# A change to a kernel

A Trainium2 kernel in raw Bass. Each change is traced through the code before it is run; then its result is given, and at the end why.

## The inputs

From the reference program:

~~~python
D_MODEL = 1024
BATCH = 1
SEQ = 256
DEPTH = 1
RET_HEADS = 4
RET_DK = 256
RET_DV = 512
RET_CHUNK = 128
RET_QK_W = RET_HEADS * RET_DK
RET_V_W = RET_HEADS * RET_DV
ATT_GROUPS = ((128, 1), (512, 4), (2048, 16))
N_ATT_GROUPS = len(ATT_GROUPS)
ATT_HEADS_PER_GROUP = 4
ATT_HEAD_DIM = 128
ATT_GROUP_W = ATT_HEADS_PER_GROUP * ATT_HEAD_DIM
N_ATT_HEADS = N_ATT_GROUPS * ATT_HEADS_PER_GROUP
REL_BUCKETS = 32
REL_MAX_DIST = 2048
D_FF = 4 * D_MODEL
N_BRANCHES = 2
RMS_EPS = 1e-6
GN_EPS = 1e-5
ROPE_BASE = 10000.0
IN_SIZES = ([RET_QK_W, RET_QK_W, RET_V_W, RET_V_W]
            + [ATT_GROUP_W] * (3 * N_ATT_GROUPS)
            + [D_MODEL] * N_BRANCHES)
IN_COLS = sum(IN_SIZES)
IN_OFFSETS = [sum(IN_SIZES[:i + 1]) for i in range(len(IN_SIZES) - 1)]
DEPTH_2 = 2
MLA_HEADS = 8
MLA_NOPE = 64
MLA_ROPE = 32
MLA_V = 64
MLA_Q_RANK = 256
MLA_KV_RANK = 128
Q_BLOCK = 128
POS_MAX_OFFSET = 4096
MLSTM_HEADS = 4
MLSTM_DH = 64
MLSTM_CHUNK = 64
M_INIT = -1e30
TOP_K = 2
def setup_inputs(seed=0):
    out = dict(first_inputs(seed))
    for name, value in second_inputs(seed + 1).items():
        if name != "x":
            out[name + "_2"] = value
    return out
def setup_inputs(seed=0):
    import zlib
    import numpy as np
    out = dict(_drawn_inputs(seed))
    spreads = {}
    factors = {'norm1_g': 3.435,
     'ret_gn_g': 5.767,
     'ret_gn_b': 5.675,
     'norm2_g': 2.747,
     'mla_q_norm_2': 8.0,
     'mla_kv_norm_2': 8.0,
     'mlstm_norm_2': 8.0,
     'ssd_conv_b_2': 8.0,
     'ssd_d_2': 8.0,
     'ssd_norm_2': 6.902,
     'router_group_b_2': 8.0,
     'router_expert_b_2': 7.161}
    for name, (base, spread) in spreads.items():
        noise = np.random.default_rng([zlib.crc32(name.encode()), seed]).standard_normal(out[name].shape)
        drawn = base * np.exp(spread * noise) if base else spread * noise
        out[name] = __import__('jax').numpy.asarray(drawn.astype(out[name].dtype))
    for name, factor in factors.items():
        out[name] = (out[name] * factor).astype(out[name].dtype)
    return out
~~~

## The kernel

This version passes the check below. Parts that the changes do not touch are left out, as marked.

~~~python
from contextlib import ExitStack
import concourse.bass as bass
import numpy as np
from concourse import mybir
F32 = mybir.dt.float32
F32R = mybir.dt.float32r
I32 = mybir.dt.int32
ALU = mybir.AluOpType
ACT = mybir.ActivationFunctionType
AX = mybir.AxisListType
P = 128
S = 256
TOK = S // P
D = 1024
KC = D // P
NT = 512
RH, RDK, RDV = 4, 256, 512
GROUPS = ((128, 1), (512, 4), (2048, 16))
AH, ADH = 4, 128
N_AH = len(GROUPS) * AH
BUCKETS, MAX_DIST = 32, 2048
FF_TILES = 4096 // NT
# ... lines 23 to 30 left out
EXPERTS, EGROUPS, EPG = 16, 4, 4
# ... lines 32 to 38 left out
PIECE = 2
UP = 4
N_RET_IN = 12
N_ATT_IN = 9
N_GATE = 4
U_RET_IN = 0
U_ATT_FIRST = U_RET_IN + N_RET_IN * UP
# ... lines 46 to 53 left out
N_ADA = len(ADA_ORDER)
U_MIX = 16 * 6
QUARTERS = 4
QC = KC // QUARTERS
# ... lines 58 to 64 stand in the diff
def hidden_hi(e, q):
    return 4 * (e - 1) + 2 * q + 2
def hidden_read(e, q):
    return 6 * (e - 1) + 3 * q + 1
# ... lines 69 to 73 left out
PRE = 3
# ... lines 75 to 85 left out
ORDER = (1, 0, 2, 3)
# ... lines 87 to 89 left out
E_PIECES = 6 // PIECE
# ... lines 91 to 122 left out
ROUTER = KC * (EGROUPS + EXPERTS)
ROW2 = {}
_at = 0
for _n, _w in (("ln1_g", D), ("ln1_b", D), ("ln2_g", D), ("ln2_b", D), ("q_norm", 256), ("kv_norm", 128),
# ... lines 127 to 131 left out
LN_ROWS = 4 * D
# ... lines 133 to 141 left out
def head_at(p, after):
    q = p - after
    g, h = q // PER_GROUP, q % PER_GROUP // 2
    return g * AH + h if q >= 0 and q % 2 == 0 and g < len(GROUPS) and h < AH else None
def first_unit(j, u):
    return U_RET_IN + PRE * u + j
def ret_tile_end(j):
    return first_unit(j, UP - 1) + 1 if j < PRE else U_RET_IN + (j + 1) * UP
def of_dve(n):
    return sum(k < n for k in DVE_LO)
# ... lines 152 to 155 left out
def program(nc, A):
    ctx = ExitStack()
    with ctx:
# ... lines 159 to 162 left out
        def sem(name):
            return ctx.enter_context(nc.semaphore(name))
# ... lines 165 to 172 left out
        x_sb = sb("x_sb", [P, TOK, D])
        mod = sb("mod", [P, 6 * D])
        ident = sb("ident", [P, P])
        with nc.sbuf_tensor("arena", [P, 20480], F32) as arena:
# ... lines 177 to 179 left out
        sm = sb("sm", [P, 896])
        pos_i = sb("pos_i", [P, TOK], I32)
        og_i = sb("og_i", [P, EGROUPS + 1], I32)
        G = pb("G", [P, 2, NT])
        AC = pb("AC", [P, 4, NT])
        T = pb("T", [P, 2, NT])
        AC_tok = AC[:, :, :].rearrange("p (t c) n -> p t (c n)", t=TOK)
# ... lines 187 to 194 stand in the diff
        ident_loaded = sem("ident_loaded")
        cst_loaded = sem("cst_loaded")
        pos_loaded = sem("pos_loaded")
        lo_ready = sem("lo_ready")
# ... lines 199 to 215 left out
        c_ready = sem("c_ready")
# ... lines 217 to 219 left out
        bias_stored = sem("bias_stored")
# ... lines 221 to 228 left out
        rel_loaded = [sem("rel_loaded%d" % g) for g in range(len(GROUPS))]
# ... lines 230 to 281 left out
        scale_sum = sem("scale_sum")
# ... lines 283 to 339 left out
        sinR = arena[:, 20224:20480].rearrange("p (t n) -> p t n", t=TOK)
        quarter_home = [w_raw[:, a:a + PIECE, :].rearrange("p u n -> p (u n)") for a in (4, 6)]
        quarter_home += [arena[:, a:a + PIECE * UNIT] for a in (12288, 14336, 7680, 9728, 1536, 3584)]
# ... lines 343 to 349 stand in the diff
        tab = sm[0:BUCKETS + 1, 480:480 + N_AH]
        row_banks = [AC[0:AH, 1 + g, :] for g in range(len(GROUPS))]
        bias_vec = arena[0:AH, 6144:7680].rearrange("p (g n) -> p g n", g=len(GROUPS))
        h_sb = arena[:, 3072:5120].rearrange("p (t n) -> p t n", t=TOK)
# ... lines 354 to 360 stand in the diff
            return aqkT[j // 3 % 2][:, 4 * (j % 3):4 * (j % 3) + 4, :].rearrange("p (b x) s -> p b (x s)", b=2)
        rel = [W[:, 0:1536], mod[:, 0:1536], arena[:, 18432:19968]]
        rel = [r.rearrange("p (h n) -> p h n", h=AH) for r in rel]
        a_e = arena[:, 9 * 1024:9 * 1024 + 768].rearrange("p (b n) -> p b n", b=2)
        a_eT = [W[:, 1536:1920], mod[:, 1536:1920]]
# ... lines 366 to 385 left out
        row2 = {n: mod[:, a:b] for n, (a, b) in ROW2.items()}
        V2 = mod[:, ROWS2 + 8:ROWS2 + 8 + 1024].rearrange("p (t n) -> p t n", t=TOK)
# ... lines 388 to 415 left out
        xk_hi, xk_lo = [arena_r[:, a:a + TOK * D].rearrange("p (t n) -> p t n", t=TOK) for a in (10240, 10240 + TOK * D)]
# ... lines 417 to 437 left out
        SP = sm[:, 708:740].rearrange("p (t n) -> p t n", t=TOK)
# ... lines 439 to 460 left out
        def spans(d):
            return ((0, 0, S), (1, P, S)) if d == 0 else ((0, 0, P), (1, 0, S))
        def done(n):
# ... lines 464 to 471 stand in the diff
            def piece(at, s):
                src = A["w_stream"][at] if isinstance(at, int) else A["w_stream"][bass.ds(at, 1), :, :].rearrange("o p n -> p (o n)")
                sp.dma_start(w_raw[:, s * PIECE:(s + 1) * PIECE, :].rearrange("p u n -> p (u n)"), src).then_inc(raw_landed[s], 16)
            def lows_done(n):
                if n <= U_JOINED:
                    sp.wait_ge(lo_ready, n - of_dve(n))
                    if of_dve(n):
                        sp.wait_ge(lo_dve, of_dve(n))
# ... lines 480 to 493 stand in the diff
            def quarter(q):
                for h in range(2):
                    sp.dma_start(quarter_home[2 * q + h], A["w_stream"][2 * q + h]).then_inc(quarter_landed[2 * (q % 2) + h], 16)
            first_units(0)
            first_units(1)
            quarter(1)
            sp.wait_ge(ada_used, KC // 2)
            piece(2 * n_ring + 2, 2)
            quarter(2)
            lows_done(PIECE)
            piece(3 * n_ring, 0)
            sp.wait_ge(ada_used, 2 * KC)
            quarter(3)
            lows_done(2 * PIECE)
            piece(3 * n_ring + 1, 1)
            sp.dma_start(arena[:, 19968:20480], A["const1"][:, 1536:2048]).then_inc(cst_loaded, 16)
            sp.wait_ge(ada_used, KC)
            piece(3 * n_ring - 1, n_ring - 1)
            sp.dma_start(inv_row, A["inv_freq"].partition_broadcast(P)).then_inc(pos_loaded, 16)
            sp.dma_start(pos_i[:, :], A["pos_col"]).then_inc(pos_loaded, 16)
            for r in range(1, U_MIX // (RAW - PIECE)):
                for s in range(2 if r == 1 else 0, n_ring):
                    if s == n_ring - 1:
                        sp.wait_ge(ada_used, ADA_FIRST + PIECE * r)
# ... lines 518 to 520 left out
                if r == 2:
                    sp.dma_start(arena[:, 18432:19968], A["const1"][:, 0:1536]).then_inc(decay_loaded, 16)
            for s in range(n_ring):
                if s == n_ring - 1:
                    sp.wait_ge(ada_used, ADA_FIRST + (N_ADA - 2) * KC)
                else:
                    sp.wait_ge(lo_ready, U_MIX - (RAW - PIECE) + PIECE * (s + 1))
                piece((U_MIX // RAW + N_ADA) * n_ring + s, s)
            with sp.Fori(U_MIX // RAW + 1, U_LAYERS // RAW) as i:
                for s in range(n_ring):
                    sp.wait_ge(lo_ready, i * RAW + PIECE * (s + 1) - RAW)
                    piece(i * n_ring + (N_ADA * n_ring + s), s)
            def expert_piece(at, s):
                src = A["w_expert"][bass.ds(at, 1), :, :].rearrange("o p n -> p (o n)")
                sp.dma_start(w_raw[:, s * PIECE:(s + 1) * PIECE, :].rearrange("p u n -> p (u n)"), src).then_inc(raw_landed[s], 16)
            for l in range(LAYERS):
                n = l * L_UNITS + U_LAYERS
                with sp.Fori(0, L_MOE // RAW) as i:
                    for s in range(n_ring):
                        sp.wait_ge(lo_ready, i * RAW + n + (PIECE * (s + 1) - RAW))
                        piece(i * n_ring + l * (L_MOE // PIECE) + (U_LAYERS // PIECE + N_ADA * n_ring + s), s)
                def row_of(at):
                    return sp.value_load(og_i[0:1, at:at + 1], min_val=0, max_val=(EGROUPS - 1) * EPG * E_PIECES)
                def first_units(at):
                    for u, done_sem in enumerate((unit_landed, raw_landed[0])):
                        src = A["w_expert"][bass.ds(at, 1), :, u * UNIT:(u + 1) * UNIT].rearrange("o p n -> p (o n)")
                        sp.dma_start(w_raw[:, u, :], src).then_inc(done_sem, 16)
                sp.wait_ge(og_ready, 2 * l + 1)
                row = {DOUBLE: row_of(EGROUPS)}
                p = 0
                for v in range(-1, VISITS):
                    for u, j in ([(v + 1, 0), (v + 1, 1)] if v + 1 < VISITS else []) + ([(v, 2)] if v >= 0 else []):
                        if u == 1 and j == 0:
                            sp.wait_ge(og_ready, 2 * l + 2)
                        if ORDER[u % EPG] not in row:
                            row[ORDER[u % EPG]] = row_of(ORDER[u % EPG])
                        sp.wait_ge(lo_ready, n + (L_MOE + PIECE * (p + 1) - RAW))
                        at = row[ORDER[u % EPG]] + (l * (EXPERTS * E_PIECES) + u // EPG * E_PIECES + j)
                        if p == 0:
                            first_units(at)
                        else:
                            expert_piece(at, p % n_ring)
                        p += 1
            for t in range(TOK):
                for b in range(HALVES):
                    cols = slice(b * NT, (b + 1) * NT)
                    sp.wait_ge(x_ready, HALVES * (LAYERS * TOK + t) + b + 1)
                    sp.dma_start(A["out"][0, t * P:(t + 1) * P, cols], x_sb[:, t, cols]).then_inc(out_stored, 16)
            sp.wait_ge(out_stored, 16 * TOK * HALVES)
        @block.gpsimd
        def _(pool):
            pool.memset(mod[:, 2 * D:], 0.0).then_inc(mod_cleared_b, 1)
            def lo(n, k, width):
                raw = raw_slot(n + k) if isinstance(n, int) else k % RAW
                pool.wait_ge(hi_ready, n + (k + 1))
                for a in range(0, UNIT, width):
                    cols = slice(a, a + width)
                    i = pool.tensor_tensor(w_lo[:, k % SLOTS, cols], w_raw[:, raw, cols],
                                           w_hi[:, k % SLOTS, cols].bitcast(F32), ALU.subtract)
# ... lines 580 to 584 left out
            for g in range(len(GROUPS)):
                pool.tensor_copy(onehot_r[:, g, :], onehot[:, g, :]).then_inc(onehot_round, 1)
            for k in range(U_MIX):
                if k not in DVE_LO:
# ... lines 589 to 619 left out
        def _(act):
            def hi(n, k):
# ... lines 622 to 625 left out
                act.wait_ge(raw_landed[raw // PIECE], landed)
# ... lines 627 to 655 left out
            def square(at, t, c):
                act.wait_ge(res_ready, at + HALVES * t + c + 1)
                act.activation(h_sb[:, t, c * NT:(c + 1) * NT], x_sb[:, t, c * NT:(c + 1) * NT], ACT.Square,
# ... lines 659 to 675 left out
            def mod_rows(i):
                act.wait_ge(mod_sum, i - 1)
                v = ADA_ORDER[i]
                act.activation(mod[:, v * D:(v + 1) * D].rearrange("p (b n) -> p b n", b=2), G[:, :, :], ACT.Copy).then_inc(mod_out, 1)
            act.dma_start(onehot, A["onehot"]).then_inc(bias_in_loaded, 16)
            act.dma_start(tab[0:BUCKETS, :], A["rel_bias"]).then_inc(bias_in_loaded, 16)
            act.wait_ge(mod_cleared_b, 1)
            act.dma_start(mod[0:1, 2 * D:], A["b_ada"][:, 2 * D:]).then_inc(ada_b2_loaded, 16)
            act.wait_ge(c_loaded, 16)
            act.activation(csil, ccol, ACT.Silu).then_inc(c_ready, 1)
# ... lines 686 to 693 left out
            def turned_quarter(q):
                act.wait_ge(h_turned, q + 1)
                act.activation(xT_hi[:, QC * q:QC * (q + 1), :], h_full.rearrange("p (c n) -> p c n", n=S), ACT.Copy).then_inc(t_hi, 1)
            his(U_RET_IN, U_RET_IN + 1)
            turned_quarter(0)
            his(U_RET_IN + 1, U_RET_IN + 2)
            for g in range(len(GROUPS)):
                act.wait_ge(bias_row, g + 1)
                act.activation(bias_vec[:, g, :], row_banks[g], ACT.Copy).then_inc(bias_rows_out, 1)
            his(U_RET_IN + 2, U_RET_IN + PRE + 2)
            for q in range(1, QUARTERS):
# ... lines 705 to 713 stand in the diff
                def turned(q, tk):
                    act.wait_ge(rqk_ready, 2 * q + tk + 1)
                    act.activation(qkT[:, 4 * q:4 * (q + 1), tk * P:(tk + 1) * P],
                                   T[:, tk, :].rearrange("p (c n) -> p c n", n=P), ACT.Copy).then_inc(rqk_out, 1)
                last = U_RET_IN + UP * (j + 2)
                his(U_RET_IN + max(UP * (j + 1) + early, PRE * UP - 1), last - 1)
                if len(copies) > TOK:
                    for q, tk in copies[:TOK]:
# ... lines 722 to 727 stand in the diff
                for q, tk in copies[-TOK:]:
                    turned(q, tk)
                if 6 <= j < 6 + RH:
                    h = j - 6
                    act.wait_ge(ro_ready, h + 1)
                    act.activation(tile(h), AC[:, 2:4, :], ACT.Copy).then_inc(ro_out, 1)
                    his(U_RET_IN + UP * (j + 2), U_RET_IN + UP * (j + 2) + 1)
                    root(R_GN + h, sm[:, 32 + 2 * h:34 + 2 * h])
                if 8 <= j < N_RET_IN:
# ... lines 737 to 743 stand in the diff
                    return
                flat = A["rel_scratch"].rearrange("h p n -> h (p n)")[g * AH:(g + 1) * AH, :]
                for t, (c0, n) in enumerate(((0, P), (P, S))):
                    a = S - 1 - t * P
# ... lines 748 to 751 left out
            for p in range(-UP, N_POS):
# ... lines 753 to 764 left out
                if k is not None:
                    g, h = k // AH, k % AH
# ... lines 767 to 769 left out
                    if k == N_AH - 1:
# ... lines 771 to 777 left out
            act.wait_ge(ao_ready, N_AH)
            act.dma_start(norm2_row, A["norm2_g"].partition_broadcast(P)).then_inc(norm2_loaded, 16)
# ... lines 780 to 796 left out
            act.dma_start(arena[:, 17024:17664], A["const2"]).then_inc(cst2_loaded, 16)
            act.dma_start(sel, A["row_select"]).then_inc(cst2_loaded, 16)
            act.dma_start(slot_iota, A["slot_iota"].partition_broadcast(P)).then_inc(cst2_loaded, 16)
            act.wait_ge(h_ready, 2 * HALVES * TOK)
            act.dma_start(row2["ln2_g"], A["norm_f_g"].partition_broadcast(P)).then_inc(normf_loaded, 16)
            act.dma_start(mod[:, LN_ROWS:ROWS2], A["rows2"][0, LN_ROWS:ROWS2].partition_broadcast(P)).then_inc(rows_loaded, 16)
            act.dma_start(cvw, A["conv_col"][0]).then_inc(rows_loaded, 16)
# ... lines 804 to 819 left out
            act.activation(alpha_i[:, :], ident[:, :], ACT.Copy, scale=ALPHA)
# ... lines 821 to 828 left out
            for l in range(LAYERS):
# ... lines 830 to 845 left out
                act.dma_start(mod[:, 0:LN_ROWS], A["rows2"][l, 0:LN_ROWS].partition_broadcast(P))\
# ... lines 847 to 890 left out
                for p in range(N_POS2 + 1):
# ... lines 892 to 928 left out
                    if p == 8:
                        act.wait_ge(unit_used, n + done(L_REST + 2 * UP))
                        act.activation(P2[:, :, 3 * NT:4 * NT], AC[:, 0:2, :], ACT.Copy).then_inc(g_free, 1)
# ... lines 932 to 997 left out
                def gathered(q):
                    act.wait_ge(t_ready, t + (LT_MOE + q + 1))
                    for c in (2 * q, 2 * q + 1):
                        cols = AC[:, q, c % 2 * S:(c % 2 + 1) * S]
# ... lines 1002 to 1004 left out
                def first_hi():
# ... lines 1006 to 1008 left out
                    for w, done_sem in ((slice(0, NT), half_hi), (slice(NT, UNIT), hi_ready)):
# ... lines 1010 to 1021 left out
                act.dma_start(cvw, A["conv_col"][l + 1]).then_inc(rows_loaded, 16)
# ... lines 1023 to 1070 left out
        def _(pe):
# ... lines 1072 to 1119 left out
            def keep_busy(out, count):
                for k in range(count):
                    pe.matmul(out[:, 0:P], ident[:, :], ident[:, :], start=True, stop=True)
            def turn_x(n, t, src, ready, at, busy=(0, 0)):
                for b in range(2):
# ... lines 1125 to 1127 left out
                    pe.wait_ge(ready, at + b + 1)
# ... lines 1129 to 1147 left out
            def down_step(n, k, c, y, t, banks, first, last, y_hi=yT_hi, y_lo=yT_lo):
# ... lines 1149 to 1151 left out
                for j in banks:
                    w = slice(j * NT, (j + 1) * NT)
                    i = mm3(AC[:, 2 * t + j, :], y_hi[:, y, t * P:(t + 1) * P], y_lo[:, y, t * P:(t + 1) * P],
                            w_hi[:, s, w], w_lo[:, s, w], first, last)
                return i
            def down(n, k, nch, first, last, c0=0, y_hi=yT_hi, y_lo=yT_lo):
                for c in range(nch):
                    for t in range(TOK):
                        i = down_step(n, k, c, c0 + c, t, (0, 1), first and c == 0, last and c == nch - 1, y_hi, y_lo)
# ... lines 1161 to 1187 left out
            def turn(n, src, nch):
                for t in range(TOK):
                    if not (isinstance(n, int) and n < TOK):
                        pe.wait_ge(t_lo, n + t - 1)
                    for c in range(nch):
                        i = pe.transpose(T[:, t, c * P:(c + 1) * P], src[:, t, c * P:(c + 1) * P], ident[:, :])
# ... lines 1194 to 1212 left out
            def hidden_up(e):
                for u in range(UP):
# ... lines 1215 to 1222 left out
                    for c in range(KC):
                        w = slice(c * P, (c + 1) * P)
# ... lines 1225 to 1228 left out
            def bias_rows_of(g):
                pe.wait_ge(onehot_round, g + 1)
                for half_tab in (tab_hi, tab_lo):
                    i = pe.matmul(row_banks[g], half_tab[:, g * AH:(g + 1) * AH], onehot_r[:, g, :],
                                  start=half_tab is tab_hi, stop=half_tab is tab_lo)
                i.then_inc(bias_row, 1)
            def mod_sums(i):
# ... lines 1236 to 1239 left out
                for b in range(2):
                    k = pe.matmul(G[:, b, :], ones_col.to_broadcast([P, P]), mod[:, v * D + b * NT:v * D + (b + 1) * NT], start=True, stop=True)
                k.then_inc(mod_sum, 1)
            def quarter_turn(q):
                for i in range(QC):
                    for t in range(TOK):
                        c = QC * q + i
                        o = pe.transpose(turn_bank(q)[:, i * S + t * P:i * S + (t + 1) * P], xs[:, t, c * P:(c + 1) * P], ident[:, :])
                o.then_inc(t_ready, 1)
            def quarter_sums(q):
                pe.wait_ge(ada_summed, q + 1)
                for i in range(2 * QC):
                    o = pe.matmul(sum_cols(q)[:, i:i + 1], mod1[:, q, i * P:(i + 1) * P], ones_col, start=True, stop=True)
# ... lines 1253 to 1262 stand in the diff
                    pe.wait_ge(rope_done, j + 1)
                    if n >= 2:
                        pe.wait_ge(rqk_out, n - 1)
                    for c in range(4):
                        i = pe.transpose(T[:, tk, c * P:(c + 1) * P], tile(j)[:, tk, c * P:(c + 1) * P], ident[:, :])
# ... lines 1268 to 1285 left out
            pre_banks = (G, AC[:, 0:2, :], AC[:, 2:4, :])
            for u in range(QUARTERS):
                pe.wait_ge(t_lo, T_H1 + u + 1)
                for j in range(PRE):
# ... lines 1290 to 1303 stand in the diff
            for j in range(PRE - 1, N_RET_IN):
                if j >= PRE:
                    if j < 10:
                        pe.wait_ge(g_free, G_CREDIT + (j - 1 if j != 4 else 2))
                    else:
                        pe.wait_ge(rg_gated, j - 9)
                    up(0, U_RET_IN + j * UP, (G, AC)[j % 2])
# ... lines 1311 to 1329 left out
            def att_scores(k):
                h, qk = k % AH, aqkT[k // AH % 2]
                pe.wait_ge(g_free, G_CREDIT + M_ATT_IN + 3 * (k // AH) + 2)
                if k >= 1:
                    pe.wait_ge(as_out, k)
                pe.matmul(AC[:, 2, 0:P], qk[:, h, 0:P], qk[:, AH + h, 0:P], start=True, stop=True)
                pe.matmul(AC[:, 2, P:384], qk[:, h, P:S], qk[:, AH + h, :], start=True, stop=True).then_inc(as_ready, 1)
            def att_turn(k):
# ... lines 1338 to 1341 left out
                for c in range(3):
                    i = pe.transpose(T[:, b, c * P:(c + 1) * P], a_e[:, b, c * P:(c + 1) * P], ident[:, :])
                i.then_inc(aeT_ready, 1)
            def att_values(k):
                b, v = k % 2, tile(3 * (k // AH) + 2)[:, :, k % AH * ADH:(k % AH + 1) * ADH]
                pe.wait_ge(g_free, G_CREDIT + M_ATT_IN + 3 * (k // AH) + 3)
# ... lines 1348 to 1370 left out
            pe.wait_ge(ao_out, N_AH)
# ... lines 1372 to 1384 left out
            keep_busy(T[:, 0, :], 15)
# ... lines 1386 to 1403 left out
            for l in range(LAYERS):
# ... lines 1405 to 1627 left out
                def router_biases(c0, c1):
                    raw = raw_slot(n + L_ROUTER)
                    pe.wait_ge(raw_landed[raw // PIECE], (raw_round(n + L_ROUTER) + 1) * 16)
                    for c in range(c0, c1):
                        at = ROUTER + KC + c
# ... lines 1633 to 1748 left out
                for i_t in range(2):
                    for t in range(TOK):
                        pe.transpose(T[:, 1, i_t * S + t * P:i_t * S + (t + 1) * P], hot[:, t, i_t * P:(i_t + 1) * P].bitcast(F32), ident[:, :])
# ... lines 1752 to 1765 left out
                def add_rows(t, c):
                    if l == LAYERS - 1:
                        pe.matmul(AC[:, 2 * t + c, :], alpha_i[:, :], x_sb[:, t, c * NT:(c + 1) * NT], start=False, stop=False)
# ... lines 1769 to 1774 left out
                for j in range(2):
                    for c in range(2):
# ... lines 1777 to 1779 left out
                        w = slice(j * NT, (j + 1) * NT)
# ... lines 1781 to 1794 left out
        def _(dve):
            dep = dve.drain
            def lo(n, dst_hi, dst_lo, c0, nch):
                for t in range(TOK):
                    dve.wait_ge(t_hi, n + t + 1)
                    s = slice(t * P, (t + 1) * P)
# ... lines 1801 to 1805 left out
            def lo_x_half(n, t, b):
                dve.wait_ge(t_hi, n + b + 1)
                chunks, s = slice(4 * b, 4 * b + 4), slice(t * P, (t + 1) * P)
# ... lines 1809 to 1816 left out
            def rstd(n, ap, scale, eps, meanwhile=None):
                dep()
                dve.tensor_scalar(ap, ap, scale, eps, ALU.mult, ALU.add).then_inc(var_ready, 1)
                if meanwhile:
                    meanwhile()
                dve.wait_ge(std_ready, n + 1)
                dve.reciprocal(ap, ap)
                dep()
            def half(c):
                return slice(c * NT, (c + 1) * NT)
# ... lines 1827 to 1833 left out
            def rms_var(at, t):
                dve.wait_ge(sumsq_ready, at + HALVES * (t + 1))
                dve.tensor_tensor(var[t], ssq[:, HALVES * t:HALVES * t + 1], ssq[:, HALVES * t + 1:HALVES * t + 2], ALU.add)
                dep()
                dve.tensor_scalar(var[t], var[t], 1.0 / D, 1e-6, ALU.mult, ALU.add).then_inc(var_ready, 1)
# ... lines 1839 to 1842 left out
            def wide(row, t=TOK):
                return row.unsqueeze(1).to_broadcast([P, t, row.shape[1]])
# ... lines 1845 to 1847 left out
            def norm_scale(sc, A1, g_loaded):
                dve.wait_ge(g_loaded, 16)
                dve.scalar_tensor_tensor(A1, mod[:, sc * D:(sc + 1) * D], 1.0, A1, ALU.add, ALU.mult)
# ... lines 1851 to 1853 left out
            def shifted(t, c, sh, src):
                dve.tensor_tensor(h_sb[:, t, half(c)], src, mod[:, sh * D + c * NT:sh * D + (c + 1) * NT], ALU.add).then_inc(h_ready, 1)
            def dve_lo(i):
# ... lines 1857 to 1869 stand in the diff
                m = mod[:, v * D:(v + 1) * D]
                for s in range(s0, s1):
                    q = (i * KC + s) // PIECE - 2 * (RAW // PIECE)
                    raw = RAW - PIECE + s % PIECE
                    dve.wait_ge(raw_landed[raw // PIECE], 16 * (q + 2))
                    dve.scalar_tensor_tensor(m, w_raw[:, raw, :], csil[:, s:s + 1], m, ALU.mult, ALU.add).then_inc(ada_used, 1)
# ... lines 1876 to 1882 stand in the diff
            for k in range(4):
                dve.memset(wt4[:, k:k + 1], 4.0 - k)
                dve.memset(tie[:, k:k + 1], 3.0 - k)
# ... lines 1886 to 1888 left out
            dep()
            dve.wait_ge(bias_in_loaded, 32)
            dve.tensor_copy(tab_hi, tab)
# ... lines 1892 to 1925 stand in the diff
                dve.wait_ge(unit_used, done(ret_tile_end(j)))
                x = tile(j).rearrange("p t (h x n) -> p t h x n", h=2, x=2)
                raw = (G, AC[:, 0:2, :], AC[:, 2:4, :], AC[:, 0:2, :])[j].rearrange("p t (h x n) -> p t h x n", h=2, x=2)
# ... lines 1929 to 1931 left out
                c, s = [r.unsqueeze(2).to_broadcast([P, TOK, 2, P]) for r in (cosR, sinR)]
# ... lines 1933 to 1940 left out
            def ret_in_tile(j):
                read_tile(tile(j), (G, AC)[j % 2], done(U_RET_IN + (j + 1) * UP))
# ... lines 1943 to 1947 left out
            def group_norm(h):
                o, cols = tile(h), slice(h * RDV, (h + 1) * RDV)
# ... lines 1950 to 1959 left out
                rstd(R_GN + h, sd, 1.0, 1e-5)
# ... lines 1961 to 1964 left out
                dve.tensor_tensor(o, o, wide(mod[:, cols]), ALU.mult)
                dep()
                dve.tensor_tensor(o, o, wide(W[:, cols]), ALU.add)
# ... lines 1968 to 1982 left out
            ret_in_tile(4)
            ret_in_tile(5)
            dve.wait_ge(decay_loaded, 16)
# ... lines 1986 to 1992 stand in the diff
            ret_in_tile(7)
            ada_piece(5)
            group_norm(1)
# ... lines 1996 to 2008 left out
            dve.memset(sm[:, 893:894], 0.0).then_inc(lo_ready, len(DVE_LO))
# ... lines 2010 to 2021 left out
            for p in range(-UP, N_POS):
# ... lines 2023 to 2031 left out
                if k is not None:
                    g, h = k // AH, k % AH
# ... lines 2034 to 2052 left out
            dve.tensor_tensor(adiff.rearrange("p (g n) -> p g n", g=3), amx.rearrange("p (g n) -> p g n", g=3),
                              aM.unsqueeze(1).to_broadcast([P, 3, 8]), ALU.subtract).then_inc(lse_diff, 1)
# ... lines 2055 to 2061 left out
            dve.tensor_tensor(afac.rearrange("p (g n) -> p g n", g=3), afac.rearrange("p (g n) -> p g n", g=3),
                              aD.unsqueeze(1).to_broadcast([P, 3, 8]), ALU.mult)
            dep()
            dve.wait_ge(ao_out, N_AH)
            for g in range(3):
                for h in range(AH):
                    for t in range(TOK):
                        k = (g * AH + h) * 2 + t
# ... lines 2070 to 2169 left out
            def normed(n, t, g, b, out_sem, meanwhile=None, src=x_sb):
# ... lines 2171 to 2223 left out
            for l in range(LAYERS):
# ... lines 2225 to 2270 left out
                rope(qh[:, :, :, NOPE:NOPE + hr], qh[:, :, :, NOPE + hr:QD], t1, t2,
                     *[v.unsqueeze(2).to_broadcast([P, TOK, MH, hr]) for v in (cosM, sinM)]).then_inc(q_ready, 1)
# ... lines 2273 to 2279 left out
                dve.tensor_copy(KF.rearrange("p t (h d) -> p t h d", d=QD)[:, :, :, NOPE:QD],
                                kr.unsqueeze(2).to_broadcast([P, TOK, MH, ROPE])).then_inc(kv_ready, 1)
# ... lines 2282 to 2322 left out
                def mla_out(h):
# ... lines 2324 to 2326 left out
                    dve.tensor_tensor(HB[:, :, h * MV:(h + 1) * MV], AC[:, 3, 0:2 * MV].rearrange("p (t n) -> p t n", t=TOK),
                                      mrden[:, 2 * h:2 * h + 2].unsqueeze(2).to_broadcast([P, TOK, MV]), ALU.mult).then_inc(mo_out, 1)
# ... lines 2329 to 2428 left out
                dve.wait_ge(raw_landed[raw // PIECE], (raw_round(n + L_ROUTER) + 1) * 16)
                dve.tensor_copy(sm[:, 336:336 + 2 * KC], w_raw[:, raw, ROUTER:ROUTER + 2 * KC])
                dve.tensor_tensor(w_raw[:, raw, SCALED:SCALED + ROUTER].rearrange("p (c n) -> p c n", c=KC),
                                  w_raw[:, raw, 0:ROUTER].rearrange("p (c n) -> p c n", c=KC),
                                  w_raw[:, raw, ROUTER:ROUTER + KC].unsqueeze(2).to_broadcast([P, KC, ROUTER // KC]), ALU.mult).then_inc(router_scaled, 1)
# ... lines 2434 to 2546 left out
                for q in range(UP):
# ... lines 2548 to 2550 left out
                    if q == 0:
                        k = L_MOE
                        for w, in_sem, in_n, out_sem in ((slice(0, NT), half_hi, l + 1, half_lo), (slice(NT, UNIT), hi_ready, n + (k + 1), lo_ready)):
# ... lines 2554 to 2557 left out
                    if q == 2:
# ... lines 2559 to 2571 left out
                        dve.tensor_tensor(comb, r_o.unsqueeze(3).to_broadcast([P, TOK, EGROUPS, EPG]),
                                          r_1.unsqueeze(2).to_broadcast([P, TOK, EGROUPS, EPG]), ALU.mult).then_inc(route_in, 1)
# ... lines 2574 to 2578 left out
                def visit_hidden(v):
# ... lines 2580 to 2583 left out
                    at = ORDER[v % EPG] * EPG + v // EPG
# ... lines 2585 to 2661 left out
def weight_stream(a):
    w_in = up_units(a["w_in"][0])
    for j in range(N_ATT_IN):
        if turned_tile(j):
            at = (N_RET_IN + j) * UP
            w_in[at:at + UP] = turned_units(a["w_in"][0][:, (N_RET_IN + j) * NT:(N_RET_IN + j + 1) * NT])
    order = sorted(range(PRE * UP), key=lambda k: first_unit(k // UP, k % UP))
    w_in = np.concatenate([w_in[order], w_in[PRE * UP:]], axis=0)
    parts = [w_in[:U_RET_OUT], down_units(a["w_ret_out"][0]), w_in[U_RET_OUT:], down_units(a["w_att_out"][0]), down_units(a["w_o"][0])]
    ff1 = np.concatenate([up_units(a["w_ff1"][0][:, 0:NT]), turned_units(a["w_ff1"][0][:, NT:])], axis=0).reshape(FF_TILES, UP, P, UNIT)
    ff2 = down_units(a["w_ff2"][0]).reshape(FF_TILES, 4, P, UNIT)
    parts += ffn_units(ff1, ff2)
    for l in range(LAYERS):
        w = a["w_in_2"][l]
        at, sizes = {}, (("cq", 256), ("ckv", 128), ("kr", 32), ("mq", 256), ("mk", 256), ("mv", 256), ("mo", 256),
                         ("mg", 16), ("z", 256), ("xbc", XBC), ("dt", 8))
        c = 0
        for name, n in sizes:
            at[name] = w[:, c:c + n]
            c += n
        first = padded(np.concatenate([at[k] for k in ("cq", "ckv", "kr", "mg", "dt")], axis=1), NT)
        rest = np.concatenate([at[k] for k in ("xbc", "z", "mq", "mk", "mv", "mo")], axis=1)
        tiles = up_units(np.concatenate([first, rest], axis=1))
        parts.append(tiles[:2 * UP])
        parts.append(a["mla_w_ukv_2"][l].reshape(1, P, UNIT))
        parts.append(padded(a["mla_w_uq_2"][l].reshape(2, P, MH * QD), UNIT))
        parts.append(tiles[2 * UP:])
        parts.append(down_units(a["w_out_2"][l]))
        we = a["router_expert_w_2"][l].transpose(1, 0, 2).reshape(D, EXPERTS)
        router = np.concatenate([a["router_group_w_2"][l], we], axis=1)
        affine = np.concatenate([a[k][l].reshape(KC, P).T for k in ("ln1_g_2", "ln1_b_2")], axis=1)
        router = np.concatenate([router.reshape(KC, P, -1).transpose(1, 0, 2).reshape(P, -1), affine], axis=1)
        parts.append(padded(router[None], UNIT))
    units = np.concatenate(parts, axis=0).reshape(-1, RAW, P, UNIT)
    ada = a["w_ada"][0].reshape(KC, P, N_ADA, D).transpose(2, 0, 1, 3)[list(ADA_ORDER)]
    quarters = a["w_ada"][0].reshape(KC, P, N_ADA, QUARTERS, QC * P)[:, :, 0:2].transpose(3, 0, 1, 2, 4)
    quarters = quarters.reshape(QUARTERS, KC // 2, 2, P, QW).transpose(0, 1, 3, 2, 4).reshape(-1, KC, P, UNIT)
    ada = np.concatenate([quarters, ada[2:]], axis=0)
    units, ada = units.reshape(-1, PIECE, P, UNIT), ada.reshape(-1, PIECE, P, D)
    first, n_first = 2 * RAW // PIECE, U_MIX // PIECE
    mixed = np.concatenate([units[:n_first].reshape(-1, RAW // PIECE - 1, PIECE, P, UNIT), ada[first:, None]], axis=1)
    units = np.concatenate([ada[:first], mixed.reshape(-1, PIECE, P, UNIT), units[n_first:]], axis=0)
    return by_piece(units)
def by_piece(units):
    return np.ascontiguousarray(units.reshape(-1, PIECE, P, UNIT).transpose(0, 2, 1, 3)).reshape(-1, P, PIECE * UNIT)
def expert_pieces(a):
    parts = []
    for l in range(LAYERS):
        both = np.concatenate([a["expert_w_gate_2"][l], a["expert_w_up_2"][l]], axis=2)
        for w, down in zip(both, a["expert_w_down_2"][l]):
            parts += [up_units(w), down_units(down)]
    return by_piece(np.concatenate(parts, axis=0))
# ... lines 2714 to 2719 left out
def shape_constants():
# ... lines 2721 to 2725 left out
    decay = np.concatenate([dec, dec[:, :, 0:P]], axis=2).transpose(1, 0, 2).reshape(P, -1).astype(f)
# ... lines 2727 to 2729 left out
    by_p = lambda v: v.reshape(TOK, P, half).transpose(1, 0, 2).reshape(P, -1).astype(f)
    const1 = np.concatenate([decay, by_p(np.cos(ang)), by_p(np.sin(ang))], axis=1)
    onehot = np.zeros((BUCKETS + 1, len(GROUPS), NT), f)
    for g, (win, dil) in enumerate(GROUPS):
        for c in range(NT):
# ... lines 2735 to 2741 left out
    const2 = np.concatenate([tri_f, tri_b, np.ones((P, P), f), mask_f, mask_b], axis=1)
    select = np.zeros((P, 16), f)
    for at in (0, ROW_LO):
        for c in range(4):
            select[at + c, c] = -1.0
            select[at + ROW_B + c, 4 + c] = -1.0
        for c in range(8):
            select[at + 4 + c, 8 + c] = 1.0
    hr = ROPE // 2
    inv_freq = f(10000.0) ** (-np.arange(0, ROPE, 2, dtype=f) / f(ROPE))
    return {"identity": np.eye(P, dtype=f), "const1": const1, "onehot": onehot.reshape(BUCKETS + 1, -1), "const2": const2,
            "row_select": select, "inv_freq": inv_freq.astype(f).reshape(hr)}
def kernel(**inputs):
# ... lines 2755 to 2757 left out
    arrays = shape_constants()
    arrays["w_stream"] = weight_stream(a)
    arrays["w_expert"] = expert_pieces(a)
    arrays["slot_iota"] = np.arange(1, S + 1, dtype=np.float32)
    arrays["c_col"] = a["c"].reshape(KC, P).T
    arrays["x"] = a["x"]
# ... lines 2764 to 2770 stand in the diff
    rows = [np.concatenate([a[n][l].reshape(-1) for n in
                            ("ln1_g_2", "ln1_b_2", "ln2_g_2", "ln2_b_2", "mla_q_norm_2", "mla_kv_norm_2", "mlstm_gate_bias_2",
                             "ssd_dt_bias_2", "ssd_a_log_2", "ssd_d_2", "ssd_norm_2", "mlstm_norm_2", "router_group_b_2",
                             "router_expert_b_2")]) for l in range(LAYERS)]
    arrays["rows2"] = np.stack(rows + rows[-1:])
    conv = [np.concatenate([a["ssd_conv_w_2"][l].T.reshape(XBC_CH, P, CONV).transpose(1, 0, 2).reshape(P, -1),
                            a["ssd_conv_b_2"][l].reshape(XBC_CH, P).T], axis=1) for l in range(LAYERS)]
    arrays["conv_col"] = np.stack(conv + conv[-1:])
    arrays = {n: np.ascontiguousarray(v) for n, v in arrays.items()}
    nc = bacc.Bacc("TRN2", target_bir_lowering=False, num_devices=1)
    A = {n: nc.dram_tensor(n, v.shape, mybir.dt.from_np(v.dtype), kind="ExternalInput").ap() for n, v in arrays.items()}
    A["rel_scratch"] = nc.dram_tensor("rel_scratch", (N_AH, P + 1, NT), F32, kind="Internal").ap()
    A["out"] = nc.dram_tensor("out", a["x"].shape, F32, kind="ExternalOutput").ap()
    program(nc, A)
    r = run_bass_kernel_spmd(nc, [arrays], core_ids=[0])
    return r.results[0]["out"]
~~~

## The check

Each version is built for the chip and then run in the instruction-level simulator with its race detector on. The run must end, and the outputs must be finite and agree with the reference within bounds. A version can fail by a data race, a semaphore race, a deadlock, NaN or inf, wrong values, a read of memory that it has not written, or a refusal by the build. The simulator fills memory that was never written with NaN and refuses most reads of bytes that still belong to an earlier tile.

## Change 1, to the kernel above

~~~diff
--- before.py
+++ after.py
@@ -58,7 +58,8 @@
 QW = 2 * QC * P
 ADA_FIRST = QUARTERS * KC
 N_SUMMED = QUARTERS - 2
-DVE_LO = [U_RET_IN, U_RET_IN + 10] + [U_RET_IN + UP * j - 1 for j in (11, 12, 13)]
+PE_SUM = KC - 1
+DVE_LO = [U_RET_IN + 10, U_RET_IN + 11] + [U_RET_IN + UP * j - 1 for j in (11, 12, 13)]
 U_JOINED = U_ATT_FIRST + UP
 def half_out(e, q):
     return 4 * (e - 1) + 2 * q + 1
@@ -187,8 +188,6 @@
         quarter_landed = [sem("quarter_landed%d" % q) for q in range(2 * 2)]
         raw_landed = [sem("raw_landed%d" % s) for s in range(RAW // PIECE)]
         c_loaded = sem("c_loaded")
-        mod_cleared_a = sem("mod_cleared_a")
-        ada_b_loaded = sem("ada_b_loaded")
         ada_used = sem("ada_used")
         x_loaded = sem("x_loaded")
         rstd_done = sem("rstd_done")
@@ -343,7 +342,8 @@
         mod1 = mod[:, 0:QUARTERS * QW].rearrange("p (q n) -> p q n", q=QUARTERS)
         xs = W.rearrange("p (t n) -> p t n", t=TOK)
         h_full = arena[:, 11776:12288]
-        a_col, s_col, g_col = [sm[:, a:a + KC] for a in (336, 344, 352)]
+        ccol, g_col, a_col = [sm[:, a:a + KC] for a in (336, 344, 208)]
+        b_col = sm[:, 352:352 + 2 * KC]
         onehot = arena[0:BUCKETS + 1, 0:1536].rearrange("p (g n) -> p g n", g=len(GROUPS))
         onehot_r = arena_r[0:BUCKETS + 1, 18432:19968].rearrange("p (g n) -> p g n", g=len(GROUPS))
         tab_hi, tab_lo = [arena_r[0:BUCKETS + 1, a:a + N_AH] for a in (5632, 5632 + N_AH)]
@@ -354,7 +354,7 @@
         ones_col = sm[:, 894:895]
         norm2_row = arena[:, 12288:13312]
         var = [sm[:, 16 + t:17 + t] for t in range(TOK)]
-        ccol, csil = sm[:, 0:8], sm[:, 8:16]
+        csil = sm[:, 8:16]
         ssq = sm[:, 200:204]
         aqkT = [qkT[:, 8 * b:8 * b + 8, :] for b in range(2)]
         def turned_home(j):
@@ -464,8 +464,10 @@
             return n + SLOTS
         def turn_bank(q):
             return T[:, q % 2, :]
+        def sum_bank(q):
+            return T[:, (q + 1) % 2, :]
         def sum_cols(q):
-            return T[:, (q + 1) % 2, 0:2 * QC]
+            return sum_bank(q)[:, 0:2 * QC]
         turned_at = {2: (0,), 3: (1,), 4: (2, 3)}
         @block.sync
         def _(sp):
@@ -480,14 +482,11 @@
                 else:
                     sp.wait_ge(lo_ready, n)
             n_ring = RAW // PIECE
-            sp.dma_start(ccol, A["c_col"]).then_inc(c_loaded, 16)
+            sp.dma_start(sm[:, 336:336 + 4 * KC], A["c_col"]).then_inc(c_loaded, 16)
             sp.dma_start(x_sb[:, :, :], A["x"].rearrange("b (t p) d -> p (b t) d", p=P)).then_inc(x_loaded, 16)
+            sp.dma_start(ident[:, :], A["identity"]).then_inc(ident_loaded, 16)
             piece(0, 2)
-            sp.wait_ge(mod_cleared_a, 1)
-            sp.dma_start(mod[0:1, 0:2 * D], A["b_ada"][:, 0:2 * D]).then_inc(ada_b_loaded, 16)
             piece(1, 3)
-            sp.dma_start(g_col, A["norm1_g"]).then_inc(ident_loaded, 16)
-            sp.dma_start(ident[:, :], A["identity"]).then_inc(ident_loaded, 16)
             def first_units(s):
                 for u in range(PIECE):
                     sp.dma_start(w_raw[:, s * PIECE + u, :], A["w_stream"][2 * n_ring + s][:, u * UNIT:(u + 1) * UNIT]).then_inc(raw_landed[s], 16)
@@ -705,9 +704,7 @@
                 turned_quarter(q)
                 his(U_RET_IN + PRE * q + 2, U_RET_IN + min(PRE * (q + 1) + 2, PRE * UP - 1))
             act.wait_ge(bias_rows_out, len(GROUPS))
-            for g in range(len(GROUPS)):
-                act.dma_start(A["rel_scratch"][g * AH:(g + 1) * AH, 0:P, :],
-                              bias_vec[:, g, :].unsqueeze(1).to_broadcast([AH, P, NT])).then_inc(bias_stored, 16)
+            act.dma_start(A["rel_scratch"][:, P, :].rearrange("(g h) n -> h g n", h=AH), bias_vec).then_inc(bias_stored, 16)
             for j in range(1, N_RET_IN + 1):
                 early = 1 if 7 <= j < 7 + RH else 0
                 copies = [(q, tk) for q in turned_at.get(j, ()) for tk in range(TOK)]
@@ -722,6 +719,8 @@
                         turned(q, tk)
                 his(last - 1, last)
                 if j == 5:
+                    act.wait_ge(bias_stored, 16)
+                    act.dma_start(A["rel_scratch"][:, 0:P, :], A["rel_scratch"][:, P:P + 1, :].to_broadcast([N_AH, P, NT])).then_inc(bias_stored, 16)
                     act.wait_ge(t_lo, T_H1 + QUARTERS)
                     act.dma_start(mod[:, 0:2048], A["gn_g"].partition_broadcast(P)).then_inc(gn_loaded, 16)
                     act.dma_start(W, A["gn_b"].partition_broadcast(P)).then_inc(gn_loaded, 16)
@@ -737,7 +736,7 @@
                     act.wait_ge(unit_used, done(U_RET_IN + UP * (j + 1)))
                     act.activation(tile(j), (G, AC)[j % 2][:, 0:2, :], ACT.Silu).then_inc(rg_gated, 1)
             act.wait_ge(y_ready, RH)
-            act.wait_ge(bias_stored, 16 * len(GROUPS))
+            act.wait_ge(bias_stored, 32)
             def load_bias(q):
                 g = q // 2
                 if q % 2 or g >= len(GROUPS):
@@ -1253,10 +1252,18 @@
                 o.then_inc(scale_sum, 1)
             for g in range(len(GROUPS)):
                 bias_rows_of(g)
-            pe.wait_ge(ident_loaded, 32)
+            pe.wait_ge(ident_loaded, 16)
+            keep_busy(G[:, 0, :], 7)
+            pe.wait_ge(c_ready, 1)
+            pe.wait_ge(raw_landed[3], 16)
+            for i in range(2 * QC):
+                at = (PE_SUM - KC // 2) * QW + i * P
+                o = pe.matmul(G[:, 1, i:i + 1], quarter_home[1][:, at:at + P], csil[:, PE_SUM:PE_SUM + 1], start=True, stop=True)
+            o.then_inc(scale_sum, 1)
             pe.wait_ge(h_ready, HALVES * TOK)
             quarter_turn(0)
             quarter_sums(0)
+            keep_busy(G[:, 0, :], 8)
             def ret_turn(j):
                 for tk in range(TOK):
                     n = 2 * j + tk
@@ -1290,14 +1297,14 @@
                     k = first_unit(j, u)
                     if u == 0 and j == 1:
                         pe.wait_ge(bias_rows_out, len(GROUPS))
+                    if j == PRE - 1 and u + 1 < QUARTERS:
+                        quarter_sums(u + 1)
                     low_half(0, k)
                     for t in range(TOK):
                         for q in range(QC):
                             ch, w = QC * u + q, slice(q * NT, (q + 1) * NT)
                             i = mm3(pre_banks[j][:, t, :], xT_hi[:, ch, t * P:(t + 1) * P], xT_lo[:, ch, t * P:(t + 1) * P],
                                     w_hi[:, k % SLOTS, w], w_lo[:, k % SLOTS, w], ch == 0, ch == KC - 1)
-                        if t == 0 and j == PRE - 1 and u + 1 < QUARTERS:
-                            quarter_sums(u + 1)
                     i.then_inc(unit_used, 1)
                     if j == 0 and u + 1 < QUARTERS:
                         quarter_turn(u + 1)
@@ -1857,13 +1864,20 @@
                 k = DVE_LO[i]
                 dve.wait_ge(hi_ready, k + 1)
                 dve.tensor_tensor(w_lo[:, k % SLOTS, :], w_raw[:, raw_slot(k), :], w_hi[:, k % SLOTS, :].bitcast(F32), ALU.subtract).then_inc(lo_dve, 1)
-            def ada_quarter(q, h):
-                dve.wait_ge(quarter_landed[2 * (q % 2) + h] if q else raw_landed[2 + h], 32 if q == 3 else 16)
-                for s in range(KC // 2):
-                    dve.scalar_tensor_tensor(mod1[:, q, :], quarter_home[2 * q + h][:, s * QW:(s + 1) * QW],
-                                             csil[:, h * KC // 2 + s:h * KC // 2 + s + 1], mod1[:, q, :], ALU.mult, ALU.add).then_inc(ada_used, 1)
+            def ada_quarter(q, s0, s1):
+                last = KC - 1 if q else PE_SUM - 1
+                for s in range(s0, s1):
+                    h = s // (KC // 2)
+                    if s % (KC // 2) == 0:
+                        dve.wait_ge(quarter_landed[2 * (q % 2) + h] if q else raw_landed[2 + h], 32 if q == 3 else 16)
+                    w = quarter_home[2 * q + h][:, s % (KC // 2) * QW:(s % (KC // 2) + 1) * QW]
+                    if s == 0:
+                        dve.tensor_scalar(mod1[:, q, :], w, csil[:, 0:1], None, ALU.mult).then_inc(ada_used, 1)
+                    else:
+                        dve.scalar_tensor_tensor(sum_bank(q) if s < last else mod1[:, q, :], w, csil[:, s:s + 1],
+                                                 sum_bank(q) if s > 1 else mod1[:, q, :], ALU.mult, ALU.add).then_inc(ada_used, 1)
                     dep()
-                if h == 1:
+                if s1 == last + 1:
                     dve.memset(sm[:, 892:893], 0.0).then_inc(ada_summed, 1)
             def ada(i, s0, s1):
                 v = ADA_ORDER[i]
@@ -1876,7 +1890,6 @@
                     dep()
                 if s1 == KC:
                     dve.memset(sm[:, 892:893], 0.0).then_inc(ada_summed, 1)
-            dve.memset(mod[:, 0:2 * D], 0.0).then_inc(mod_cleared_a, 1)
             dve.memset(sm[:, 892:893], 0.0).then_inc(unit_used, SLOTS)
             dve.memset(sm[:, 893:894], 0.0).then_inc(g_free, G_CREDIT)
             dve.memset(ones_col, 1.0)
@@ -1892,34 +1905,43 @@
             dep()
             dve.tensor_tensor(tab_lo, tab, tab_hi.bitcast(F32), ALU.subtract).then_inc(tab_split, 1)
             dve.wait_ge(c_ready, 1)
-            dve.wait_ge(ada_b_loaded, 16)
-            ada_quarter(0, 0)
+            b_scale = b_col.rearrange("p (q v c) -> p q v c", v=2, c=QC)[:, :, 1, :]
+            dve.tensor_scalar(b_scale, b_scale, 1.0, None, ALU.add)
             dve.wait_ge(sumsq_ready, 1)
-            rstd(0, sm[:, 16:18], 1.0 / D, 1e-6)
+            rstd(0, sm[:, 16:18], 1.0 / D, 1e-6, lambda: ada_quarter(0, 0, 1))
             dve.memset(sm[:, 892:893], 0.0).then_inc(rstd_done, 1)
-            ada_quarter(0, 1)
-            dve.wait_ge(ident_loaded, 32)
-            def turned_quarter(q):
-                cols = slice(QC * q, QC * (q + 1))
-                dve.wait_ge(scale_sum, q + 1)
-                dve.scalar_tensor_tensor(a_col[:, cols], sum_cols(q)[:, QC:2 * QC], 1.0, g_col[:, cols], ALU.add, ALU.mult)
-                dve.tensor_copy(s_col[:, cols], sum_cols(q)[:, 0:QC])
+            ada_quarter(0, 1, PE_SUM)
+            dve.wait_ge(scale_sum, 1)
+            dve.tensor_tensor(b_col[:, 0:2 * QC], G[:, 1, 0:2 * QC], b_col[:, 0:2 * QC], ALU.add).then_inc(ada_used, 1)
+            dep()
+            def turned_quarter(q, meanwhile=None):
+                cols, b = slice(QC * q, QC * (q + 1)), b_col[:, 2 * QC * q:2 * QC * (q + 1)]
+                dve.wait_ge(scale_sum, q + 2)
+                dve.tensor_tensor(b, sum_cols(q), b, ALU.add)
+                dep()
+                dve.tensor_tensor(a_col[:, cols], b[:, QC:2 * QC], g_col[:, cols], ALU.mult)
                 dep()
                 for i in range(QC):
                     c = QC * q + i
                     o = dve.tensor_scalar(h_full[:, i * S:(i + 1) * S], turn_bank(q)[:, i * S:(i + 1) * S],
-                                          a_col[:, c:c + 1], s_col[:, c:c + 1], ALU.mult, ALU.add)
+                                          a_col[:, c:c + 1], b[:, i:i + 1], ALU.mult, ALU.add)
                 o.then_inc(h_turned, 1)
                 dep()
+                if meanwhile:
+                    meanwhile()
                 dve.wait_ge(t_hi, T_H1 + q + 1)
                 dve.tensor_tensor(xT_lo[:, cols, :], h_full.rearrange("p (c n) -> p c n", n=S),
                                   xT_hi[:, cols, :].bitcast(F32), ALU.subtract).then_inc(t_lo, 1)
+            turned_quarter(0)
+            ada_quarter(1, 0, KC)
+            ada_quarter(2, 0, 1)
+            turned_quarter(1, lambda: ada_quarter(2, 1, 2))
+            ada_quarter(2, 2, KC)
+            ada_quarter(3, 0, 1)
+            turned_quarter(2, lambda: ada_quarter(3, 1, 2))
+            ada_quarter(3, 2, KC)
+            turned_quarter(3)
             dve_lo(0)
-            turned_quarter(0)
-            for q in range(1, QUARTERS):
-                for h in range(2):
-                    ada_quarter(q, h)
-                turned_quarter(q)
             dve_lo(1)
             dve.wait_ge(cst_loaded, 16)
             def rotate(j):
@@ -1986,7 +2008,7 @@
             decayed(0)
             decayed(1)
             ada_piece(4)
-            dve.wait_ge(bias_stored, 16 * len(GROUPS))
+            dve.wait_ge(bias_stored, 16)
             ret_in_tile(6)
             group_norm(0)
             decayed(2)
@@ -2764,7 +2786,7 @@
     arrays["rel_bias"] = a["rel_bias"]
     first_b = a["b_ada"][:, 0:2 * D].reshape(-1, 2, QUARTERS, QC * P).transpose(0, 2, 1, 3).reshape(-1, 2 * D)
     arrays["b_ada"] = np.concatenate([first_b, a["b_ada"][:, 2 * D:]], axis=1)
-    arrays["norm1_g"] = a["norm1_g"].reshape(KC, P).T
+    arrays["c_col"] = np.concatenate([a[k].reshape(KC, P).T for k in ("c", "norm1_g")] + [first_b.reshape(-1, P).T], axis=1)
     for name, src in (("norm2_g", "norm2_g"), ("norm_f_g", "norm_f_g"), ("gn_g", "ret_gn_g"), ("gn_b", "ret_gn_b")):
         arrays[name] = a[src].reshape(-1)
     arrays["pos_col"] = a["positions_2"].reshape(TOK, P).T
~~~

### Trace

1. The hunks in order.
- `PE_SUM = KC - 1` = 7 is new. `DVE_LO` changes from units 0, 10, 43, 47, 51 to 10, 11, 43, 47, 51, still five.
- `mod_cleared_a` and `ada_b_loaded` go.
- In `sm`, ccol is 336:344, g_col 344:352, b_col 352:368 and a_col 208:216.
- `sum_bank(q)` names T[:, (q+1)%2, :].
- SP makes one `c_col` load of 32 columns. The b_ada and norm1_g loads go, and ident moves earlier.
- ACT stores the bias once into row P of `rel_scratch`, then copies DRAM to DRAM at j == 5. The `bias_stored` thresholds become 16 and 32.
- PE gets keep_busy on G bank 0, four one-column matmuls into G bank 1, and `quarter_sums(u + 1)` ahead of `low_half`.
- DVE gets `ada_quarter(q, s0, s1)` accumulating in T, a split `turned_quarter`, and a new order.
- The host packs `c_col`.

2. Sizes: KC = 8 and QUARTERS = 4, so QC = 2 and QW = 512. `sum_bank` is one 2 KiB bank of 512 fp32, which `mod1[:, q, :]` fills exactly. `sum_cols` is 4 columns.

3. Does the packed column agree with its readers? `first_b` has order (q, v, QC*P); reshaped to rows of 128 and transposed it gives 16 columns (q, v, c). `"p (q v c)"` with v=1 picks the scale half, and `b[:, QC:2 * QC]` is that half of quarter q. The widths are 8 + 8 + 16 = 32 = 4*KC, the loaded span. The +1 is applied once to b_scale before any sum. Readers: ACT waits c_loaded 16 before csil, and DVE waits `c_ready`, which follows. This replaces the removed ident_loaded 32 and ada_b_loaded waits. Other users of sm 208:216 and 360:368 at that time are not printed.

4. With the memset of mod[:, 0:2D] removed, who writes mod1 first? `if s == 0: dve.tensor_scalar(mod1[:, q, :], w, csil[:, 0:1], None, ALU.mult)`. At s=1 in1 is mod1 and the output is PSUM; s=2 up to last-1 stay in PSUM; s=last reads PSUM and writes mod1. A `dep()` follows each. One input is PSUM and one SBUF, as the Trainium skill's PSUM page allows (at most one PSUM tensor input on VectorE), and the PSUM writes are fp32. For q=0 last is 6, and for the others 7.

5. Quarter 0's missing row s=7: PE reads `quarter_home[1]` at (7-4)*512 + i*128, i=0..3, ending at 2048, the end of the piece. It waits `c_ready` 1 and `raw_landed[3]` 16. Can the slot be refilled under it? `piece(3 * n_ring - 1, n_ring - 1)` waits ada_used 8. DVE gives 7 from s=0..6, and the eighth comes from the add on `G[:, 1, 0:2 * QC]` after `scale_sum` 1, so the refill follows PE's read. `piece(2 * n_ring + 2, 2)` waits 4, which is s=0..3. The totals stay 8 per quarter, so ADA_FIRST = 32 still holds.

6. G banks: keep_busy writes bank 0 while DVE reads bank 1. PE's next write of G[:, 1] waits `t_lo` T_H1+1, which DVE raises in `turned_quarter(0)` after that read. The ident operand is covered by `ident_loaded` 16. Other waits on ident_loaded at 32 are not visible.

7. Do T banks collide between DVE accumulation and PE? The Trainium skill says two engines on one bank and quadrant at once are an error, so each quarter is walked.
- q=0: DVE accumulates in T1 while PE's `quarter_turn(0)` fills T0. `quarter_sums(0)` writes T1 only after ada_summed 1, raised after s=6 and its drain.
- `turned_quarter(0)` waits scale_sum 2 and reads T1 columns and T0, then raises t_lo. Only then does PE run unit 0 and `quarter_turn(1)` into T1.
- q=1: accumulation in T0 starts after DVE's own reads of T0. PE is at most in T1. `quarter_sums(1)` waits ada_summed 2 before T0.
- `turned_quarter(1)` waits scale_sum 3. Matmuls complete in program order, so the turn is also finished. The callback `ada_quarter(2, 1, 2)` writes T1 after the T1 reads and a `dep()`. PE's next T write, `quarter_turn(2)` into T0, waits t_lo T_H1+2, later than DVE's last T0 read.
- q=2 and q=3 repeat with the banks swapped: the callback writes T0 after its reads, `quarter_turn(3)` goes to T1 after T_H1+3, and `quarter_sums(3)` waits ada_summed 4. The last wait is scale_sum 5, which is 1 + 4. No overlap appears.

8. The s=0 terms placed before `turned_quarter(1)` and `(2)` touch only mod1[2] and mod1[3]. h_full (11776:12288) is not touched by the callbacks while ACT reads it, and quarter_home[5] ends at 11776.

9. Can the earlier `quarter_sums(u + 1)` stall a cycle? At u=0 it needs ada_summed 2. DVE needs quarter(1), issued unconditionally, and t_hi from ACT's `turned_quarter(0)`, which precedes his(1,2). At u=1 ada_summed 3 needs quarter(2), gated by ada_used 4, and t_hi for quarter 1, after his(2,5). At u=2 ada_summed 4 needs quarter(3): ada_used 16, plus lows_done(2) earlier in SP's order. That now means lo_ready 2, since of_dve(2)=0, and Pool's unit 0 and 1 need only the first two hi copies. None of these needs the sums PE is waiting for, unless SLOTS were very small, and its value is not printed.

10. Unit 11 on DVE: `dve_lo(1)` waits hi_ready 12. ACT's q=3 range is his(11,11), empty; unit 11 comes at j=1 with his(11,12). Between them stand only bias_rows_out and an asynchronous DMA start. Unit 10 is copied in his(8,11), before ACT's fourth quarter, and `dve_lo(0)` comes first on DVE, so PE can reach unit 11. Pool skips 10 and 11 through `k not in DVE_LO`. SP's lows_done(12) wants lo_dve 2 and lo_ready 10, and both arrive. The joining memset still adds 5. `low_half`'s body is left out.

11. Bias: `rel_scratch` has P+1 rows, so row P exists. Destination (h g n) and bias_vec are both [4, 3, 512]. The second DMA waits bias_stored 16, as the DMA page asks of a DMA reading another's output; it reads row P and writes rows 0..127, disjoint. Its source repeats, which is permitted. DVE's wait of 16 protects bias_vec, at arena 6144, which only the first DMA reads. The second starts after 16 is reached, so its increments cannot stand in for the first's. `load_bias` waits 32, and j == 5 always runs.

12. Weighing: bank order, counts and data layout all close on printed lines. The riskiest new access is DVE accumulating in T beside PE's turns. It closes on `pe.wait_ge(t_lo, T_H1 + u + 1)` together with `pe.wait_ge(ada_summed, q + 1)`. What remains is unseen use of sm 208:216 and hidden waits on altered semaphores. The forecast is a pass.

Verdict before the run: it passes the check (chance of passing: 84 in 100).

### Result

The version passed the check. It also gave the right result on a Trainium2 chip.

## Why change 1 passed

A near version failed with a semaphore race:

~~~text
SemaphoreRace: SP (I-64) waits for semaphore $109 ada_used >= 5, which can be met by DVE (I-11584) (incremented it to 1), DVE (I-11590) (incremented it to 2), DVE (I-11592) (incremented it to 3), DVE (I-11594) (incremented it to 4), PE (I-4282) (incremented it to 5) and also by DVE (I-11584) (incremented it to 1), DVE (I-11590) (incremented it to 2), DVE (I-11592) (incremented it to 3), DVE (I-11594) (incremented it to 4), DVE (I-11597) (incremented it to 6): on hardware the wait may pass after either.
~~~

From that version to this one:

~~~diff
--- before.py
+++ after.py
@@ -497,5 +497,5 @@
             first_units(1)
             quarter(1)
-            sp.wait_ge(ada_used, KC // 2 + 1)
+            sp.wait_ge(ada_used, KC // 2)
             piece(2 * n_ring + 2, 2)
             quarter(2)
@@ -1260,6 +1260,4 @@
                 at = (PE_SUM - KC // 2) * QW + i * P
                 o = pe.matmul(G[:, 1, i:i + 1], quarter_home[1][:, at:at + P], csil[:, PE_SUM:PE_SUM + 1], start=True, stop=True)
-                if i == 2 * QC - 2:
-                    o.then_inc(ada_used, 1)
             o.then_inc(scale_sum, 1)
             pe.wait_ge(h_ready, HALVES * TOK)
@@ -1915,5 +1913,5 @@
             ada_quarter(0, 1, PE_SUM)
             dve.wait_ge(scale_sum, 1)
-            dve.tensor_tensor(b_col[:, 0:2 * QC], G[:, 1, 0:2 * QC], b_col[:, 0:2 * QC], ALU.add)
+            dve.tensor_tensor(b_col[:, 0:2 * QC], G[:, 1, 0:2 * QC], b_col[:, 0:2 * QC], ALU.add).then_inc(ada_used, 1)
             dep()
             def turned_quarter(q, meanwhile=None):
~~~

`ada_used` keeps SP from refilling raw slots whose weights are still being summed, and this is where the near version broke. PE now takes row `PE_SUM` of quarter 0, so DVE gives seven increments there, not eight, and one must come from elsewhere.

The near version took it from PE: `if i == 2 * QC - 2: o.then_inc(ada_used, 1)`, with SP waiting `KC // 2 + 1` = 5. The message lists both ways to meet it: DVE's four increments and then PE I-4282, or the same four and then DVE I-11597. Nothing orders PE against DVE's fifth sum, so the wait does not identify its increment. The message supplies the rule: a wait that different increments can meet is a race.

This version puts the increment on DVE's `dve.tensor_tensor(b_col[:, 0:2 * QC], G[:, 1, 0:2 * QC], b_col[:, 0:2 * QC], ALU.add).then_inc(ada_used, 1)`, after `dve.wait_ge(scale_sum, 1)`. Every printed increment is then on DVE's queue, which the PSUM page calls strict FIFO. `sp.wait_ge(ada_used, KC // 2)` means s = 0 to 3, the last readers of `quarter_home[0]`. The eighth increment also proves that PE has finished reading `quarter_home[1]`.

The near version's count of 5 already contained at least four DVE sums, so an early refill there is unlikely (inferred from the code; the message reports only the ambiguous wait).

The trace in hindsight. The forecast was right. Step 5 decided it: the refill of slot 2 waits for s=0..3, and the eighth increment comes from DVE after `scale_sum` 1. It counted correctly, 7 + 1 = 8, but did not ask whether two engines could meet one `ada_used` value, which is the near version's fault; the ordering it relied on is nonetheless the right one. The passing result settles the doubts left open in steps 3, 6, 9 and 10: other users of sm 208:216 and 360:368, hidden `ident_loaded` waits, the value of `SLOTS` and the body of `low_half`. Those steps rested on left-out lines.

To carry over. When part of a sum moves to another engine, list which engine gives each increment of the semaphore that releases its buffers. Check that each increment that could meet a wait in place of one it counts is ordered after that wait or after the increments it counts, for instance by passing the other engine's completion through the original queue.
